# A change to a kernel

A Trainium2 kernel in raw Bass. Each change is traced through the code before it is run; then its result is given, and at the end why.

## The inputs

From the reference program:

~~~python
D_MODEL = 1024
BATCH = 1
SEQ = 256
DEPTH = 2
CHUNK = 64
N_A_LAYERS = DEPTH // 2
N_B_LAYERS = DEPTH - N_A_LAYERS
A_HEADS = 8
A_HEAD_K = 128
A_HEAD_V = 128
A_QK_WIDTH = A_HEADS * A_HEAD_K
A_V_WIDTH = A_HEADS * A_HEAD_V
A_CONV = 4
A_CONV_WIDTH = 2 * A_QK_WIDTH + A_V_WIDTH
A_IN_WIDTH = 2 * A_QK_WIDTH + 2 * A_V_WIDTH + 2 * A_HEADS
B_HEADS = 16
B_HEAD_DIM = 64
B_WIDTH = B_HEADS * B_HEAD_DIM
LEFT_CHUNKS = 8
BAND = (LEFT_CHUNKS + 1) * CHUNK
REL_CLIP = 256
FFN_DIM = 2816
FFN_CONV = 3
EPS = 1e-6
NEG_INF = -1e30
DEPTH_2 = 1
CTX_LEN = 256
GRID_W = 64
RET_HEADS = 4
RET_DK = 128
RET_DV = 128
RET_CHUNK = 128
RET_W = RET_HEADS * RET_DV
RET_SCALE = RET_DK ** -0.5
ATT_HEADS = 8
ATT_KV_HEADS = 2
ATT_GROUP = ATT_HEADS // ATT_KV_HEADS
ATT_HD = 64
ATT_W = ATT_HEADS * ATT_HD
ATT_SCALE = ATT_HD ** -0.5
Q_BLOCK = 128
MIX_W = RET_W + ATT_W
D_FF = 4 * D_MODEL
ROPE_BASE = 10000.0
RQ_OFF = 0
RK_OFF = RQ_OFF + RET_HEADS * RET_DK
RG_OFF = RV_OFF + RET_W
def setup_inputs(seed=0):
    out = dict(first_inputs(seed))
    for name, value in second_inputs(seed + 1).items():
        if name != "x":
            out[name + "_2"] = value
    return out
def setup_inputs(seed=0):
    import zlib
    import numpy as np
    out = dict(_drawn_inputs(seed))
    spreads = {}
    factors = {'a_out_norm': 4.377,
     'kv_norm': 8.0,
     'b_norm': 8.0,
     'b_rel_bias': 4.945,
     'f_norm': 2.922,
     'f_conv_b': 5.925,
     'final_norm': 2.784,
     'norm1_g_2': 8.0,
     'norm2_g_2': 8.0,
     'ret_gn_g_2': 8.0,
     'q_norm_g_2': 8.0,
     'k_norm_g_2': 8.0,
     'final_norm_g_2': 2.738}
    for name, (base, spread) in spreads.items():
        noise = np.random.default_rng([zlib.crc32(name.encode()), seed]).standard_normal(out[name].shape)
        drawn = base * np.exp(spread * noise) if base else spread * noise
        out[name] = jnp.asarray(drawn.astype(out[name].dtype))
    for name, factor in factors.items():
        out[name] = (out[name] * factor).astype(out[name].dtype)
    return out
~~~

## The kernel

This version passes the check below. Parts that the changes do not touch are left out, as marked.

~~~python
from contextlib import ExitStack, contextmanager
import numpy as np
import concourse.bass as bass
from concourse import mybir
F32 = mybir.dt.float32
F32R = mybir.dt.float32r
ALU = mybir.AluOpType
ACT = mybir.ActivationFunctionType
AX = mybir.AxisListType.X
P = 128
SEQ = 256
TT = SEQ // P
D = 1024
KD = D // P
# ... lines 15 to 23 left out
RET_H = 4
ATT_H, ATT_KV, ATT_D = 8, 2, 64
FF2_TILES = 4 * D // P
# ... lines 27 to 48 left out
MOD_RING = 3
# ... lines 50 to 79 left out
for _name in ("qkv", "wo_a", "up0", "wo_b", "up1", "wo_c", "ff1"):
    STAGED[_name] = _s
    _s += BLOCKS[_name][1]
STAT = {n: i for i, n in enumerate(("a", "f0", "kv", "f1", "ctx", "x2", "n1", "n2", "fin"))}
TURN = {n: i for i, n in enumerate(("a", "f0", "kv", "f1", "ctx", "n1", "n2"))}
SCALED = {n: i for i, n in enumerate(("a", "f0", "kv", "q", "f1", "ctx", "n1", "n2"))}
GAINED = {n: i for i, n in enumerate(("a", "f0", "kv", "q", "f1"))}
SHIFTED = {n: i for i, n in enumerate(("ctx", "n1", "n2"))}
READY = {}
_c = 0
for _name in SCALED:
    READY[_name] = _c
    _c += 4
NORMED = {n: i for i, n in enumerate(("a", "ctx", "n1", "n2"))}
TAPS = {"up0": 0, "up1": 44}
DOWN_TURN_BANKS = (4, 6, 5, 7)
RES = {"down0": 4, "down1": 8, "x2": 10, "ff2": 14, "fin": 16}
PRODS = {"down0": 0, "down1": 22}
ACTS = {"down0": 0, "down1": 22, "ff2": 44}
AUX = 4
TOK_HEAD = [(16, 0), (20, 0), (8, 0), (12, 0), (16, 1), (20, 1)]
TOK_BANK = (4, 5, 6, 7, 6, 7)
DECAYS = (2, 3, 0, 1)
RET_BANKS = (0, 3, 0, 3)
RET_OUT = (2, 2, 2, 1)
ATT_PAIR = ((4, 5), (6, 7))
BAND_Y = 4
BAND_PAIRS = B_HEADS // 2
ATT_Y = BAND_Y + BAND_PAIRS
RET_Y = ATT_Y + ATT_H
class Steps:
    def __init__(self, eng, sem):
        self.eng, self.sem, self.n, self.base = eng, sem, 0, 0
    def put(self, ins):
        ins.then_inc(self.sem, 1)
        self.n += 1
        return self.n
    def wait(self, n):
        self.eng.wait_ge(self.sem, self.base + n)
    def do(self, ins):
        self.wait(self.put(ins))
    @contextmanager
    def loop(self, i, turns, each):
        first = self.n
        self.base = i * each
        yield
        assert self.n - first == each, (self.n - first, each)
        self.base = 0
        self.n = first + turns * each
def turns(eng, count, body, steps=None, each=0, between=None, before_last=None):
    head = count % 4 or 4
    for j in range(head):
        body(0, j)
    if between:
        between()
    n = (count - head) // 4
    tail = 4 if n == 1 or before_last else 0
    n -= tail // 4
    if n > 0:
        with eng.Fori(0, n) as i:
            if steps is None:
                for j in range(4):
                    body(i, head + j)
            else:
                with steps.loop(i, n, 4 * each):
                    for j in range(4):
                        body(i, head + j)
    for j in range(count - tail, count) if count > head else ():
        if before_last and j == count - 1:
            before_last()
        body(0, j)
def one(m):
    return bass.ds(m, 1)
def build(nc, a, out):
    with ExitStack() as ctx:
        def sb(name, shape, dt=F32, where=ctx):
            return where.enter_context(nc.sbuf_tensor(name, shape, dt))
        def sem(name):
            return ctx.enter_context(nc.semaphore(name))
        raw = sb("raw", [P, RAW, 1024])
# ... lines 160 to 165 stand in the diff
        cst = sb("cst", [P, N_CONSTS])
        rows_a = sb("rows_a", [P, 152])
        stage = sb("stage", [P, 2, 2, SEQ])
        cv = sb("cv", [P, 2, 2, SEQ])
        gate1 = sb("gate1", [P, D])
        gate2 = sb("gate2", [P, D])
        modc = sb("modc", [P, MOD_TILES, 2])
        gate_cols = sb("gate_cols", [P, 2, KD])
        gs1 = sb("gs1", [P, KD, 2])
        gs2 = sb("gs2", [P, KD])
        ssq = sb("ssq", [P, TT])
        ssq_part = sb("ssq_part", [P, TT])
        msq = sb("msq", [P, TT])
        rstd = sb("rstd", [P, TT])
        sqp = sb("sqp", [P, TT, 4])
        rd = sb("rd", [P, TT, SEQ])
        rdiag, rcol = rd[:, 0], rd[:, 1]
        sqf = sb("sqf", [P, TT, 2])
        q4 = sb("q4", [P, 2, TT])
# ... lines 185 to 209 stand in the diff
            ("kcn", [P, TT, 2, ATT_D]), ("rt", [P, 4, 10, 32]))
        s_fb, = place(81, ("s_fb", [P, 2, RET_H, P]))
        sT3, = place(86, ("sT3", [P, 512]))
        sT = (sT01[:, 0], sT01[:, 1], rd[:].rearrange("p a n -> p (a n)"), sT3[:])
        ap_, = place(8, ("ap_", [P, 2, TT, 512]))
        apT = [x[:].rearrange("p a b n -> p (a b) n") for x in (stage, cv)]
        hf, = place(16, ("hf", [P, TT, D]))
        zL, = place(0, ("zL", [P, KD, SEQ], F32R))
        zH = yH
        with ExitStack() as s:
            sb("pad_m", [P, 2 * TT * D], where=s)
            baw = sb("baw", [P, KD, 16], where=s)
            baH = sb("baH", [P, KD, 16], F32R, where=s)
            baL = sb("baL", [P, KD, 16], F32R, where=s)
        with ExitStack() as s:
            tok = sb("tok", [P, TT, QKV_TILES, HK], where=s)
            feat = sb("feat", [P, QKV_TILES, SEQ], where=s)
            T_ = sb("T_", [P, 16, P], where=s)
            MT = sb("MT", [P, 16, P], where=s)
            U_ = sb("U_", [P, 16, P], where=s)
            AT = sb("AT", [P, 16, P], where=s)
            zs = sb("zs", [P, TT, D], where=s)
            sm = sb("sm", [P, 24, 24], where=s)
            r32 = sb("r32", [P, 3, 32], where=s)
            modw = sb("modw", [P, MOD_RING, D], where=s)
            b8 = sb("b8", [P, 3, 16, 8], where=s)
        a8, t8, d8 = b8[:, 0], b8[:, 1], b8[:, 2]
        sel = stage[:].rearrange("p a b n -> p (a b n)")[:, 0:7 * P].rearrange("p (k n) -> p k n", k=7)
# ... lines 238 to 244 stand in the diff
            aL = sb("aL", [P, SPLIT, SEQ], F32R, where=s)
            rows_f = sb("rows_f", [P, D], where=s)
        with ExitStack() as s:
            p_b = sb("p_b", [P, 2, 4, 384], where=s)
            pT_b = sb("pT_b", [P, 2, 4, 384], where=s)
# ... lines 250 to 255 stand in the diff
            st_b = sb("st_b", [P, 2, 3, 8], where=s)
        ps = [ctx.enter_context(nc.psum_tensor(f"ps{b}", [P, 512], F32)) for b in range(8)]
        x_in = sem("x_in")
        consts_in = sem("consts_in")
        slab_in = sem("slab_in")
        slab_masked = sem("slab_masked")
        early_in = sem("early_in")
        late_in = sem("late_in")
        final_in = sem("final_in")
        unit_in = [sem(f"unit_in{i}") for i in range(RAW)]
        hi_done = sem("hi_done")
        lo_done = sem("lo_done")
        unit_done = sem("unit_done")
        bank_free = sem("bank_free")
        unstaged = sem("unstaged")
        silu_done = sem("silu_done")
        prod_done = sem("prod_done")
        a_hi = sem("a_hi")
        a_lo = sem("a_lo")
        sq_done = sem("sq_done")
        ms_done = sem("ms_done")
        rstd_done = sem("rstd_done")
        xn_done = sem("xn_done")
        turned = sem("turned")
        val_dve = sem("val_dve")
        x_bank = sem("x_bank")
        r_dve = sem("r_dve")
        r_pe = sem("r_pe")
        r_done = sem("r_done")
        tap_done = sem("tap_done")
        half_done = sem("half_done")
        hf_done = sem("hf_done")
        win_done = sem("win_done")
        x_hi = sem("x_hi")
        x_ready = sem("x_ready")
        res_done = sem("res_done")
        act_s = sem("act_s")
        dve_s = sem("dve_s")
        pool_s = sem("pool_s")
        c_ready = sem("c_ready")
        ba_done = sem("ba_done")
        ba_rows = sem("ba_rows")
        cond_ready = sem("cond_ready")
        cond_in = sem("cond_in")
        mod_in = [sem(f"mod_in{i}") for i in range(MOD_RING)]
        mod_used = sem("mod_used")
        gate_dve = sem("gate_dve")
        gate_out = sem("gate_out")
        gate_in = sem("gate_in")
        out_done = sem("out_done")
        g_act = sem("g_act")
        g_dve = sem("g_dve")
        g_sum = sem("g_sum")
        tok_pe = sem("tok_pe")
        tok_act = sem("tok_act")
        q_sq = sem("q_sq")
        q_ss = sem("q_ss")
        q_eps = sem("q_eps")
        sel_pool = sem("sel_pool")
        a8_pool = sem("a8_pool")
        a8_dve = sem("a8_dve")
        sel_pe = sem("sel_pe")
        arg_dve = sem("arg_dve")
        up_exp = sem("up_exp")
        k_scale = sem("k_scale")
        dg_pool = sem("dg_pool")
        diff_dve = sem("diff_dve")
        arg_pool = sem("arg_pool")
        row_pe = sem("row_pe")
        exp_act = sem("exp_act")
        kq_pe = sem("kq_pe")
        m_dve = sem("m_dve")
        at_dve = sem("at_dve")
        mt_pe = sem("mt_pe")
        mt_act = sem("mt_act")
        kk_pe = sem("kk_pe")
        u_pe = sem("u_pe")
        u_act = sem("u_act")
        dbl_pe = sem("dbl_pe")
        dbl_dve = sem("dbl_dve")
# ... lines 336 to 389 left out
        gate_hbm = nc.dram_tensor("gate_rows", (2, D), F32, kind="Internal").ap()
        def mod_tile(m):
            return (modw if m < MOD_LATE else modw2)[:, m % MOD_RING]
# ... lines 393 to 399 left out
        def _(sp):
# ... lines 401 to 407 left out
            def feature_major(name, w, at):
                wk = w.rearrange("(k p) n -> p k n", p=P)
                def body(i, j):
                    for f in range(2):
                        unit(i, 8, U(name) + 2 * j + f, wk[:, :, bass.ds(at(i * 4 + j, f), P)], KD)
# ... lines 413 to 420 left out
            def win_units():
                wk = a["w_in_2"][0].rearrange("(k p) n -> p k n", p=P)
                c = U("win")
                for o, n in WIN:
                    kk = 1024 // n
                    for k in range(0, KD, kk):
# ... lines 427 to 438 left out
            token_major("z", a["a_w_in"][0], 3 * D)
# ... lines 440 to 444 left out
            token_major("v", a["w_kv"], D)
# ... lines 446 to 457 left out
        def _(pe):
# ... lines 459 to 476 left out
            def feature_major(name, x, between=None, n=None):
                def body(i, j):
# ... lines 479 to 481 left out
                    for f in range(2):
                        w = [y.rearrange("p (k n) -> p k n", k=KD) for y in w_unit(i, 8, U(name) + 2 * j + f)]
                        for k in range(KD):
                            if n and isinstance(i, int) and j == 0 and f == 0 and k % 2 == 0:
                                pe.wait_ge(x_ready, READY[n] + k // 2 + 1)
                            last = three(b[:, f * SEQ:(f + 1) * SEQ], [y[:, k] for y in w],
                                         [y[:, k] for y in x], k == 0, k == KD - 1)
# ... lines 489 to 546 left out
            def turn_rows(n, rows=xn):
                for t in range(TT):
                    pe.wait_ge(xn_done, 2 * NORMED[n] + t + 1)
                    for k in range(KD):
# ... lines 551 to 741 left out
            def win_pe(X, C):
# ... lines 743 to 763 left out
                def states():
                    pe.wait_ge(m_ck, 4)
                    pe.wait_ge(bank_free, bw + 12)
                    for d in range(2):
                        for n in range(RET_H):
# ... lines 769 to 793 left out
                def att_scores(i):
# ... lines 795 to 799 left out
                    for t in range(TT):
                        mm(ps[ATT_PAIR[s][t]][:], aqT[64 * s:64 * s + 64, j, t * P:(t + 1) * P],
# ... lines 802 to 820 left out
                def ret_scores(x):
# ... lines 822 to 824 left out
                    for j in range(TT):
                        last = mm(ps[RET_BANKS[x]][:, j * SEQ:(j + 1) * SEQ], rkT[:, n, j * P:(j + 1) * P], rqT[:, n],
                                  start=True, stop=True)
                    last.then_inc(m_s, 1)
                def ret_outputs(x):
# ... lines 830 to 837 left out
                    for d, o in enumerate((b[:, 256:512], ps[RET_BANKS[x]][:, 0:256])):
                        for t in range(TT):
                            last = mm(o[:, t * P:(t + 1) * P], rqT[:, n, t * P:(t + 1) * P], s_fb[:, d, n], start=True, stop=True)
                    last.then_inc(m_o, 1)
                def ret_turn(part):
                    pe.wait_ge(y_rows, part + 1)
                    pe.wait_ge(m_od, 3 + part)
                    for f in range(2):
                        for t in range(TT):
                            o = f * SEQ + t * P
                            tr = nc.tensor.transpose(ps[2 + part][:, o:o + P], o_r[:, t, DECAYS[2 * part + f]], ident)
# ... lines 849 to 925 left out
            X, Y = [xH, xL], [yH, yL]
            X, Y = [xH, xL], [yH, yL]
# ... lines 928 to 931 left out
            for k in range(KD):
                last = three(ps[AUX][0:16, 0:SEQ], [baH[:, k], baL[:, k]], [y[:, k] for y in X], k == 0, k == KD - 1)
# ... lines 934 to 953 left out
            feature_major("up1", Y, n="f1", between=lambda: turn_rows("ctx", ctx_in))
            ready("ctx")
            down("down1", F_TILES)
            win_pe(X, [xcH, xcL])
            pe.wait_ge(m_od, RET_H)
# ... lines 959 to 963 left out
        def _(act):
# ... lines 965 to 990 left out
            def added(name, n, gain, after=None):
# ... lines 992 to 998 left out
                for j in range(4):
                    if j >= 2:
                        turned_pair(n, n, j - 2, AUX + j - 2, gain, yH)
# ... lines 1002 to 1008 left out
                    if j == 3:
                        for b in (2, 3):
                            turned_pair(n, n, b, AUX + b, gain, yH)
# ... lines 1012 to 1215 left out
            def win_act():
# ... lines 1217 to 1228 left out
                def decay(x):
# ... lines 1230 to 1233 left out
                    for d, name in enumerate(("fwd", "bwd")):
                        o, n = TABLES[name][0], DECAYS[x]
                        last = fn(wt[:, d], tb[:, o:o + 512], ACT.Exp, scale=lg[:, 4 * d + n:4 * d + n + 1])
# ... lines 1237 to 1254 left out
                def ret_stats(part, step):
# ... lines 1256 to 1259 left out
                    for x in (2 * part, 2 * part + 1):
                        for t in range(TT):
                            o, c, n = o_r[:, t, DECAYS[x]], slice(2 * x + t, 2 * x + t + 1), 2 * x + t
# ... lines 1263 to 1279 left out
                for k in range(4):
                    for t in range(TT):
                        o = TABLES["pos"][0] + 2 * k + t
                        last = fn(dec[:, k, t], lg[:, 4 * (k % 2):4 * (k % 2) + 4], ACT.Exp, scale=tb[:, o:o + 1])
# ... lines 1284 to 1301 left out
                for b in range(2):
                    act.wait_ge(q_turn, b + 1)
                    cp(aqT[:, 2 * b:2 * b + 2].rearrange("p a b -> p (a b)"), ps[4 + b][:]).then_inc(q_tact, 1)
# ... lines 1305 to 1317 left out
                for d in range(2):
                    act.wait_ge(m_state, d + 1)
                    cp(s_fb[:, d].rearrange("p a b -> p (a b)"), ps[1 + d][:], scale=HK ** -0.5).then_inc(m_sact, 1)
# ... lines 1321 to 1329 left out
                ret_turned(1, 1, rkT)
# ... lines 1331 to 1340 left out
                ret_turned(3, 0, rqT)
# ... lines 1342 to 1373 left out
            act.dma_start(baw[:], a["a_w_in"][0].rearrange("(k p) n -> p k n", p=P)[:, :, 4 * D:4 * D + 16]).then_inc(early_in, 16)
# ... lines 1375 to 1393 left out
            def ffn(l):
                up, down_ = f"up{l}", f"down{l}"
                if l == 1:
                    act.wait_ge(late_in, 64)
                    squares("ctx", ctx_in, xvc[:].rearrange("p (t k) n -> p t (k n)", t=TT))
# ... lines 1399 to 1416 left out
                turns(act, BLOCKS[up][1], body, before_last=first_tiles(down_), between=None if l == 0 else lambda: scaled(
                    "ctx", "ctx", lambda k: gs1[:, k, 1:2], lambda k: modc[:, k, 1:2], xcH, xvc))
# ... lines 1419 to 1443 left out
            def two_norms(c):
                for src, mark, base, o, junk in ((h, res_done, RES["down1"] - 4, sqp, xn[:]),
                                                 (hf, hf_done, 0, sqf, xv[:].rearrange("p (t k) n -> p t (k n)", t=TT))):
                    for t in range(TT):
                        act.wait_ge(mark, base + 2 * c + t + 1)
                        q = fn(junk[:, t, c * 512:(c + 1) * 512], src[:, t, c * 512:(c + 1) * 512], ACT.Square, scale=D ** -0.5,
# ... lines 1450 to 1464 left out
        def _(pool):
# ... lines 1466 to 1474 left out
            def mod_fetch(products, tiles=MOD_LATE):
                while fetched[0] < tiles and (fetched[0] < MOD_RING or mod_before(fetched[0] - MOD_RING + 1) <= products):
                    m = fetched[0]
                    fetched[0] += 1
                    if m >= MOD_RING:
                        pool.wait_ge(mod_used, mod_before(m - MOD_RING + 1))
                    pool.dma_start(mod_tile(m), a["w_mod_t"][m * P:(m + 1) * P, :]).then_inc(mod_in[m % MOD_RING], 16)
# ... lines 1482 to 1546 left out
            pool.dma_start(row_f1[:], a["rows_c"][:, 0:1024].partition_broadcast(P).rearrange("p a n -> p (a n)")).then_inc(late_in, 16)
            pool.dma_start(ctx_in[:], a["ctx_2"].rearrange("o (t p) d -> p (o t) d", p=P)).then_inc(late_in, 16)
            pool.dma_start(tb[:], a["tables"]).then_inc(late_in, 16)
            pool.dma_start(rows_c[:], a["rows_c"][:, 1024:1664].partition_broadcast(P).rearrange("p a n -> p (a n)")).then_inc(late_in, 16)
# ... lines 1551 to 1568 left out
            for t in range(TT):
                last = ptt(sg[:, t], sg[:, t], rows_c[:, 0:512], ALU.mult)
# ... lines 1571 to 1574 left out
            pool.wait_ge(m_o, RET_H)
# ... lines 1576 to 1579 left out
            pool.dma_start(rows_f[:], a["rows_c"][:, 1664:2688].partition_broadcast(P).rearrange("p a n -> p (a n)")).then_inc(final_in, 16)
            norm("fin")
        @block.vector
        def _(dve):
# ... lines 1584 to 1603 left out
            def mod_sums(n):
                for _ in range(n):
                    m, v = mod_at.pop(0)
                    if v == mod_products(m) - 1:
                        dve.wait_ge(mod_in[m % MOD_RING], 16 * (m // MOD_RING + 1))
# ... lines 1609 to 1625 left out
            def normed(n, src, o=None):
# ... lines 1627 to 1629 left out
                ts(msq[:], ssq[:], 1.0 / D, EPS, ALU.mult, ALU.add).then_inc(ms_done, 1)
# ... lines 1631 to 1663 left out
            def down(name, count, gate=None):
# ... lines 1665 to 1681 left out
                for c in range(2):
# ... lines 1683 to 1696 left out
                    if name == "down1":
                        for t in range(TT):
                            cc = slice(c * 512, (c + 1) * 512)
                            dve.wait_ge(res_done, RES[name] - 4 + 2 * c + t + 1)
                            tt(hf[:, t, cc], h[:, t, cc], row_f1[:, cc], ALU.mult).then_inc(hf_done, 1)
# ... lines 1702 to 1714 left out
            def added(name, n, gain, after=None):
                for j in range(4):
                    if j >= 2:
                        turned_pair(n, j - 2, AUX + j - 2, gain, yH, yL)
# ... lines 1719 to 1723 left out
                    else:
                        for b in (2, 3):
                            turned_pair(n, b, AUX + b, gain, yH, yL)
# ... lines 1727 to 1732 left out
            def mean_square(n, parts):
                dve.wait_ge(sq_done, 2 * STAT[n] + 2)
                st.do(nc.vector.tensor_reduce(ssq_part[:], sqp[:, :, 0:parts], AX, ALU.add))
                ts(msq[:], ssq_part[:], 1.0 / D, EPS, ALU.mult, ALU.add).then_inc(ms_done, 1)
# ... lines 1737 to 1966 left out
            def win_dve():
# ... lines 1968 to 1982 left out
                def query_squares(t):
                    x, _ = heads(t)
# ... lines 1985 to 1995 left out
                def key_rows(t):
                    x, xc = heads(t)
                    kn = rows_c[:, 576:640]
# ... lines 1999 to 2006 left out
                def query_rows(t):
                    x, _ = heads(t)
                    dve.wait_ge(pw_out, 5 + t)
                    st.do(tt(x[:, 0:8], x[:, 0:8], bc(st_a[:, t, 1, 0:8], ATT_D), ALU.mult))
                    st.do(tt(x[:, 0:8], x[:, 0:8], rep(rows_c[:, 512:576], 8), ALU.mult))
# ... lines 2012 to 2027 left out
                def rotate(first, t, count):
# ... lines 2029 to 2031 left out
                    u, w = (wt[:, y, 0:256].rearrange("p (n c) -> p n c", n=4) for y in range(2))
# ... lines 2033 to 2039 left out
                def decay(x):
                    dve.wait_ge(m_w, x + 1)
                    st.put(tt(wt[:, 0], wt[:, 0], table("ge"), ALU.mult))
                    st.do(tt(wt[:, 1], wt[:, 1], table("le"), ALU.mult))
                    tt(sT[DECAYS[x]], wt[:, 0], wt[:, 1], ALU.add).then_inc(m_wd, 1)
# ... lines 2045 to 2072 left out
                def ret_out(x):
                    n, b = DECAYS[x], ps[RET_OUT[x]]
                    dve.wait_ge(m_o, x + 1)
                    st.do(nc.vector.tensor_copy(o_r[:, :, n], b[:, 0:256].rearrange("p (t c) -> p t c", t=TT)))
                    for t in range(TT):
                        st.put(stt(o_r[:, t, n], b[:, 256 + t * P:256 + (t + 1) * P], dec[:, 0, t, n:n + 1],
                                   o_r[:, t, n], ALU.mult, ALU.add))
                    st.wait(st.n)
                    for t in range(TT):
                        last = stt(o_r[:, t, n], ps[RET_BANKS[x]][:, t * P:(t + 1) * P], dec[:, 1, t, n:n + 1],
                                   o_r[:, t, n], ALU.mult, ALU.add)
                    last.then_inc(m_od, 1)
                def ret_stats(part, step):
# ... lines 2086 to 2095 left out
                    else:
# ... lines 2097 to 2099 left out
                        o2 = o_r[:, :, n:n + 2].rearrange("p t n c -> p t (n c)")
# ... lines 2101 to 2146 left out
                ret_turned(2, 2, rkT)
# ... lines 2148 to 2159 left out
                ret_turned(4, 3, rqT)
# ... lines 2161 to 2199 left out
            def by_tiles(gate):
                return gate[:].rearrange("p (n k) -> p k n", k=KD)
            def table(name, t=None):
                o, n = TABLES[name]
                return tb[:, o:o + n] if t is None else tb[:, o + t * n // 2:o + (t + 1) * n // 2]
# ... lines 2205 to 2260 left out
            def ffn(l):
# ... lines 2262 to 2268 left out
                def body(i, j):
# ... lines 2270 to 2292 left out
                    elif l == 1:
                        normed("ctx", ctx_in, lambda t: ts(ctx_in[:, t], ctx_in[:, t], rstd[:, t:t + 1], None,
                                                           ALU.mult).then_inc(xn_done, 1))
                turns(dve, BLOCKS[up][1], body, st, 2 * F_TAPS - 3, before_last=first_tiles(f"down{l}"), between=None if l == 0 else lambda: scaled(
                    "ctx", "ctx", lambda k: gs1[:, k, 1:2], lambda k: modc[:, k, 1:2], xcH, xcL, xvc))
# ... lines 2298 to 2360 left out
def constants():
# ... lines 2362 to 2366 left out
    parts = [np.eye(P), np.ones((P, P)), i <= j, np.where(j < i, 0.0, NEG), np.where(j >= i, 0.0, NEG), *joins,
# ... lines 2368 to 2385 left out
def lay_out(v):
# ... lines 2387 to 2394 left out
    g["rows_c"] = flat([v["final_norm"], v["ret_gn_g_2"], v["q_norm_g_2"], v["k_norm_g_2"], v["final_norm_g_2"]])
# ... lines 2396 to 2398 left out
def program(nc, arrays):
    aps = {n: nc.dram_tensor(f"in_{n}", x.shape, mybir.dt.from_np(x.dtype), kind="ExternalInput").ap()
           for n, x in arrays.items()}
    out = nc.dram_tensor("out", (1, SEQ, D), F32, kind="ExternalOutput").ap()
# ... lines 2403 to 2411 left out
~~~

## The check

Each version is built for the chip and then run in the instruction-level simulator with its race detector on. The run must end, and the outputs must be finite and agree with the reference within bounds. A version can fail by a data race, a semaphore race, a deadlock, NaN or inf, wrong values, a read of memory that it has not written, or a refusal by the build. The simulator fills memory that was never written with NaN and refuses most reads of bytes that still belong to an earlier tile.

## Change 1, to the kernel above

~~~diff
--- before.py
+++ after.py
@@ -160,6 +160,7 @@
         wH = sb("wH", [P, SPLIT, 1024], F32R)
         wL = sb("wL", [P, SPLIT, 1024], F32R)
         h = sb("h", [P, TT, D])
+        sb("gap_x", [P, 56])
         xH = sb("xH", [P, KD, SEQ], F32R)
         xL = sb("xL", [P, KD, SEQ], F32R)
         cols = sb("cols", [P, N_COLS])
@@ -185,25 +186,26 @@
         r4 = sb("r4", [P, 2, TT])
         mhalf = sb("mhalf", [P, 32])
         lg = sb("lg", [P, 8])
+        sb("gap_places", [P, 56])
         def place(kib, *names):
             with ExitStack() as s:
                 if kib:
-                    sb(f"pad_{names[0][0]}", [P, kib * 256], where=s)
+                    sb(f"pad_{names[0][0]}", [P, int(kib * 256)], where=s)
                 return [sb(*n, where=s) for n in names]
         xn, xv, qk_t, rv, sg, aqkv, cakv = place(
             0, ("xn", [P, TT, D]), ("xv", [P, KD, SEQ]), ("qk_t", [P, TT, D]), ("rv", [P, TT, 512]), ("sg", [P, TT, 512]),
             ("aqkv", [P, TT, 768]), ("cakv", [P, TT, 256]))
         akT, dec, st_r, st_a, st_p = place(
             40, ("akT", [P, 512]), ("dec", [P, 4, TT, RET_H]), ("st_r", [P, 4, 8]), ("st_a", [P, TT, 2, 12]), ("st_p", [P, 3, 4]))
-        yL, = place(22, ("yL", [P, KD, SEQ], F32R))
-        yH, = place(48, ("yH", [P, KD, SEQ], F32R))
-        row_f1, = place(44, ("row_f1", [P, D]))
-        ctx_in, xcH, xcL, xvc, wt, tb, rows_c = place(
-            56, ("ctx_in", [P, TT, D]), ("xcH", [P, KD, SEQ], F32R),
+        yL, = place(22.15625, ("yL", [P, KD, SEQ], F32R))
+        yH, = place(47.90625, ("yH", [P, KD, SEQ], F32R))
+        row_f1, = place(43.75, ("row_f1", [P, D]))
+        ctx_in, _, xcH, xcL, xvc, wt, tb, rows_c = place(
+            56, ("ctx_in", [P, TT, D]), ("gap_xc", [P, 24]), ("xcH", [P, KD, SEQ], F32R),
             ("xcL", [P, KD, SEQ], F32R), ("xvc", [P, KD, SEQ]), ("wt", [P, 2, 512]), ("tb", [P, N_TABLES]),
             ("rows_c", [P, 640]))
         ckv, aqn, asq = place(0, ("ckv", [P, TT, D]), ("aqn", [P, TT, 10, ATT_D]), ("asq", [P, 12, ATT_D]))
-        aqT, = place(44, ("aqT", [P, 4, SEQ]))
+        aqT, = place(43.75, ("aqT", [P, 4, SEQ]))
         rope, = place(56, ("rope", [P, TT, D]))
         rqT, rkT, sT01, o_r, kcn, rt = place(
             64, ("rqT", [P, RET_H, SEQ]), ("rkT", [P, RET_H, SEQ]), ("sT01", [P, 2, 512]), ("o_r", [P, TT, RET_H, P]),
@@ -238,7 +240,7 @@
         q_sq_rows = tok[:, :, 0:8].rearrange("p t h n -> p h t n")
         P_ = feat[:, 16:24, :].rearrange("p a (b c) -> p (a b) c", b=2)
         dG = [zs[:, g // 2, (g % 2) * 512:(g % 2 + 1) * 512].rearrange("p (a b) -> p a b", a=4) for g in range(4)]
-        modw2, = place(80, ("modw2", [P, MOD_RING, D]))
+        modw2, = place(80.25, ("modw2", [P, MOD_RING, D]))
         with ExitStack() as s:
             act_a = sb("act_a", [P, FF2_TILES, SEQ], where=s)
             aH = sb("aH", [P, SPLIT, SEQ], F32R, where=s)
@@ -250,6 +252,7 @@
             kT = sb("kT", [P, KD, SEQ], where=s)
             qT = sb("qT", [P, KD, SEQ], where=s)
             vt = sb("vt", [P, TT, D], where=s)
+            sb("gap_x2", [P, 8], where=s)
             x2H = sb("x2H", [P, KD, SEQ], F32R, where=s)
             x2L = sb("x2L", [P, KD, SEQ], F32R, where=s)
             slab = sb("slab", [P, B_HEADS, SEQ], where=s)
~~~

### Trace

1. The diff, hunk by hunk.
 - `gap_x`: 56 fp32 (224 B) before `xH`; `xH`, `xL` and everything after them move up.
 - `gap_places`: another 224 B before the overlay area; `int(kib * 256)` permits fractional offsets.
 - `yL` goes from 22 to 22.15625 KiB (+160 B), `yH` from 48 to 47.90625 (-96 B), `row_f1` and `aqT` from 44 to 43.75 (-256 B).
 - `gap_xc`: 24 fp32 (96 B) after `ctx_in`; moves `xcH`, `xcL`, `xvc`, `wt`, `tb`, `rows_c`.
 - `modw2` goes from 80 to 80.25 KiB (+256 B).
 - `gap_x2`: 8 fp32 (32 B) before `x2H`; moves `x2H`, `x2L`, `slab`, `st_b`.
 No instruction, semaphore or PSUM bank changes. The only question is which bytes now alias.

2. Builder legality. 22.15625 × 256 = 5672, 47.90625 × 256 = 12264, 43.75 × 256 = 11200 and 80.25 × 256 = 20544, all whole, so `int` truncates nothing. The eight names of the `ctx_in` list now unpack with `_` in second place, and the tuple order matches. Every gap is a multiple of 4 B. The Trainium skill's SBUF page requires an operand to start at a multiple of its element size; fp32 and F32R remain on 4 B. `kib == 0` still skips the pad. Growth is under 1 KiB and `N_TABLES` is not printed, so the total cannot be formed.

3. `gap_x` and `gap_places`. Every `place(...)` and every later `with ExitStack()` block starts from the same base after `lg`, so a common shift changes no alias among them. Persistent buffers move without overlapping. No alias arises here.

4. Map of the overlay area in KiB.
 - First list: `xn` 0–8, `xv` 8–16, `qk_t` 16–24, `rv` 24–28, `sg` 28–32, `aqkv` 32–38, `cakv` 38–40.
 - At 40: `akT` 40–42, then `dec`, `st_r`, `st_a`, `st_p` with 128 + 128 + 192 + 48 = 496 B, ending near 42.48.
 - New: `row_f1`/`aqT` 43.75–47.75, `yH` 47.906–55.906, `ctx_in` 56–64, `xcH` 64.094–72.094, `xcL` –80.094, `xvc` –88.094, `wt` –92.094, then `tb`.
 - Band: `p_b` 0–12, `pT_b` –24, `kT` –32, `qT` –40, `vt` –48, `x2H` 48.031–56.031, `x2L` –64.031, `slab` –80.031, `st_b` –80.219.
 - First layer: `tok` 0–24, `feat` –48, `T_` –56, `MT` –64, `U_` –72, `AT` –80, `zs` –88, `sm` –90.25, `r32` –90.625, `modw` –102.625.

5. Does `yH` hit `row_f1` or `aqT`? The latter end at 47.75, and `yH` starts at 47.906. Left at 44 they would have reached 48 and overlapped `yH` by 96 B, so the -256 B move is what separates them. The lower edge 43.75 lies above 42.48, clear of `st_p`.

6. `yH` now takes the last 96 B of `vt` and of `feat`. `added` writes `yH` through `turned_pair`, from the PE transposes. By the names, the rows transposed come out of `wo_a` or `wo_b`, which depend on the attention output and so on all reads of `vt` or `feat`. The TensorE page says matmuls start and complete in program order, so a wait on a later transpose covers the earlier reads. No hazard shows.

7. `yL` gains 160 B of `sg[:, 1]` (30–30.156). Before, it covered `sg[:, 0]`, `rv` and the end of `qk_t`. `yL` is last read by `feature_major("up1", Y, ...)`; `win_pe` follows `down("down1", ...)`. `sg` belongs to the win stage, after that. The lower end, 22.156, stays above the 22 tiles of `act_a` (0–22).

8. `rows_f` against `aqT`. `SPLIT` is in a left-out line; if it is 4, `rows_f` sits at 40–44 and now shares 256 B with `aqT`. Its DMA follows `pool.wait_ge(m_o, RET_H)`. `rows_f` would already cover `akT` at 40–42, and `att_scores` appears to take `aqT` and `akT` in the same matmul (its last operand is cut off). Whatever orders the DMA after the `akT` reads then orders it after the `aqT` reads too.

9. The win-stage overlays on the moved context buffers. `rqT` 64–68, `rkT` 68–72, `sT01` 72–76, `o_r` 76–80, `kcn` 80–81, `rt` 81–86, `sT3` 86–88.
 - New: the tail of `xcH` shares 96 B with `sT01`. `sT01` already had to wait for the PE reads of `xcL`; `[xcH, xcL]` go through the same `win_pe` products, so one completion serves both.
 - New: the tail of `xcL` (`k` = 7, columns 232–255, second token tile) shares 96 B with `kcn[:, 0, 0, 0:24]`. Before, among the context buffers, `kcn` lay only over `xvc`, dead once `scaled` had run. Could `key_rows(0)` write `kcn` while PE still reads `xcL`? `kcn` appears to be the normalised context keys, which need a context product first. Whether other context products follow depends on the order in `WIN` and the waits of `key_rows`, both left out. Open, with risk.

10. `slab` now reaches 80.031 and shares 32 B with `zs[:, 0, 0:8]`. The old `slab` covered `U_` and `AT` exactly. Is its DMA held until `zs` is dead? The issue point is left out. Open.

11. `modw2` is three slots of 4 KiB: 80.25–84.25, –88.25, –92.25. `tb` starts at 92.094, so slot 2 shares 160 B with the first 40 columns of `tb`. Before, slot 2 ended at exactly 92 where `tb` began. The first end is now clear of `slab` and `st_b` (80.219).
 - Can `tb`'s DMA land while DVE still reads slot 2? The printed order on Pool is `row_f1`, `ctx_in`, `tb`, `rows_c`, all on `late_in`. `ctx_in` overlays `x2L` and `row_f1` overlays `vt`, so these loads follow the band layer's reads.
 - ACT does `act.wait_ge(late_in, 64)` and then `squares("ctx", ctx_in, xvc...)`, whose scratch covers slots 0 and 1. That line is the visible gate, which suggests that the modulation tiles are retired before the late loads.
 - `modw` itself (90.625–102.625) already covered `tb`, so Pool must order `tb` behind the early tiles. For the late tiles any such wait would have to be in left-out lines. Issue order on one queue would not suffice: the DMA page says two DMAs are ordered only by a completion wait.

12. Never-written bytes: the gaps are never read; `_` binds `gap_xc` and nothing uses it. Every moved buffer keeps its own writer and extent, so no NaN is exposed.

13. Weighing. No build refusal, deadlock or uninitialised read follows. Of the new aliases traced above, three remain without a printed closing line: `modw2` slot 2 with `tb`, `kcn` with `xcL`, `slab` with `zs`. If any is live on both sides, the race detector reports it first, ahead of wrong values. Against that, the printed lines place the late loads after the band layer, and the `late_in` wait before the `xvc` scratch points to retired modulation tiles. The riskiest new access is the `tb` DMA over slot 2, closed as far as can be seen by `act.wait_ge(late_in, 64)` and what must precede it. The forecast is a narrow pass, with a data race as the alternative.

Verdict before the run: it passes the check (chance of passing: 56 in 100).

### Result

The version read memory that it had not written, or went out of bounds.

~~~text
RuntimeError: Attempt to read data for sbuf tensor tb (id: 62) accessed memory that's potentially conflicting with
  - modw2 (line 156, 
~~~

## Trying a fix

Step 11 found it: `modw2` slot 2 overlaps `tb`, id 62, by 160 B; the message is cut after `modw2 (line 156, `. `modw2` must start at 80.09375, `xcL`'s end, and finish where `tb` starts. Step 9's `kcn` overlap is the same slip: its group needs 96 B too.

~~~diff
--- before.py
+++ after.py
@@ -209,8 +209,8 @@
         rope, = place(56, ("rope", [P, TT, D]))
         rqT, rkT, sT01, o_r, kcn, rt = place(
-            64, ("rqT", [P, RET_H, SEQ]), ("rkT", [P, RET_H, SEQ]), ("sT01", [P, 2, 512]), ("o_r", [P, TT, RET_H, P]),
+            64.09375, ("rqT", [P, RET_H, SEQ]), ("rkT", [P, RET_H, SEQ]), ("sT01", [P, 2, 512]), ("o_r", [P, TT, RET_H, P]),
             ("kcn", [P, TT, 2, ATT_D]), ("rt", [P, 4, 10, 32]))
-        s_fb, = place(81, ("s_fb", [P, 2, RET_H, P]))
-        sT3, = place(86, ("sT3", [P, 512]))
+        s_fb, = place(81.09375, ("s_fb", [P, 2, RET_H, P]))
+        sT3, = place(86.09375, ("sT3", [P, 512]))
         sT = (sT01[:, 0], sT01[:, 1], rd[:].rearrange("p a n -> p (a n)"), sT3[:])
         ap_, = place(8, ("ap_", [P, 2, TT, 512]))
@@ -241,5 +241,5 @@
         P_ = feat[:, 16:24, :].rearrange("p a (b c) -> p (a b) c", b=2)
         dG = [zs[:, g // 2, (g % 2) * 512:(g % 2 + 1) * 512].rearrange("p (a b) -> p a b", a=4) for g in range(4)]
-        modw2, = place(80.25, ("modw2", [P, MOD_RING, D]))
+        modw2, = place(80.09375, ("modw2", [P, MOD_RING, D]))
         with ExitStack() as s:
             act_a = sb("act_a", [P, FF2_TILES, SEQ], where=s)
~~~

`modw2` then spans 80.09375 to 92.09375 KiB, exactly `xvc` and `wt` as before the change, clear of `slab`, `xcL` and `tb`. It meets `st_b` again, which it also did in the passing version. The four offsets give whole element counts, and the win buffers regain their old relation to `xcH`, `xcL` and `xvc`. The peak space does not grow. The remaining risk is the overlap of `slab` with `zs`, or of `yL` with `sg`, reported only later. Chance of passing: 80 in 100.

The patched version passed the check.

The pass confirms the new layout as a whole: a cure in which `modw2` ends where `tb` begins. It was not run on a chip. "`modw2` must start at 80.09375" is too strong: a gap between `wt` and `tb` would also part them. "its group needs 96 B too" is unproven: the win-stage shifts were never tested alone. Given up: 160 B of `modw2`'s 256 B move, and its clearance from `st_b`.

## Why change 1 failed

The rule comes from the message: the simulator refuses most reads of bytes that still belong to another tensor. In the passing kernel slot 2 was 88–92, exactly `wt`, and `tb` began at 92, so abutment protected it.

On a chip, not run, the harm would likely be real. Those columns would hold `modw2`'s data.

The trace in hindsight. Step 11 computed the right overlap, 160 B and 40 columns, then argued it away. It took `act.wait_ge(late_in, 64)` as a sign that the modulation tiles were retired. By the printed lines, that wait shows only that the late loads landed; it names neither `mod_in` nor `mod_used`.

The scratch it cites, `xvc`, spans 80.094–88.094. That is slot 0 and all but the last 160 B of slot 1, and none of slot 2. In the passing kernel, among the context and win-stage buffers, slot 2 lay only over `wt`, whose printed uses are in the win stage, so nothing printed retired slot 2 before `tb` was loaded. The lines that fetch the late tiles into `modw2` are left out, so the place of slot 2's fetches against the load of `tb` is not shown.

The step also asked only whether `tb` could land while slot 2 was being read, not whether a slot 2 fetch could land on `tb`. Step 13 repeated the unsupported closure. It also said that the race detector would report a live alias first, and step 12 looked only for bytes never written; the check instead refused a read of bytes that belonged to another tensor.

The 32 B shared by `slab` and `zs`, left open in step 10, remain in the patched version, which the check accepted. So do the overlap of `yH` with `vt` and `feat` from step 6 and, by the map of step 4, 32 B of `x2H` with `ctx_in`, which no step lists and which the fix's remaining risks also leave out. The overlap of `kcn` with `xcL`, open in step 9, is gone from it, so no run shows whether that overlap alone would have failed.

To carry over. When overlay offsets shift by unequal amounts, recompute each pair whose distance changed, first those that used to abut exactly, and treat a new overlap as open in both write orders until an order is shown. A wait that shows one tensor's load has landed does not by itself show that the other tensor is retired.
